# A change to a kernel

A Trainium2 kernel in Tile. Each change is traced through the code before it is run; then its result is given, and at the end why.

## The inputs

From the reference program:

~~~python
D_MODEL = 1024
BATCH = 1
SEQ = 256
DEPTH = 2
HEAD_DIM = 64
A_HEADS = 8
IDX_HEADS = 4
IDX_DIM = 64
TOPK_MAX = 256
B_HEADS = 4
B_VDIM = 2 * HEAD_DIM
D_A = A_HEADS * HEAD_DIM
D_B = B_HEADS * B_VDIM
FFN_HIDDEN = -(-8 * D_MODEL // (3 * 256)) * 256
ROPE_THETA = 10000.0
EPS = 1e-6
DENSE_Q_BLOCK = 128
SPARSE_Q_BLOCK = 32
POS_OFFSET_MAX = 4096
IN_WIDTHS = (D_A, D_A, D_A,
             IDX_HEADS * IDX_DIM, IDX_DIM, IDX_HEADS,
             B_HEADS * 2 * HEAD_DIM, B_HEADS * 2 * HEAD_DIM, D_B,
             2 * D_MODEL)
D_IN = sum(IN_WIDTHS)
kernel_name = "hybrid_dsa_diffattn_gated_swiglu"
_drawn_inputs = setup_inputs
def setup_inputs(seed: int = 0) -> dict:
    key = jax.random.key(seed)
    ks = jax.random.split(key, 20)
    f32 = jnp.float32
    def dense(k, shape, fan_in):
        return jax.random.normal(k, shape, f32) * (fan_in ** -0.5)
    def gain(k, shape):
        return 1.0 + 0.02 * jax.random.normal(k, shape, f32)
    x = jax.random.normal(ks[0], (BATCH, SEQ, D_MODEL), f32)
    offset = jax.random.randint(ks[1], (BATCH, 1), 0, POS_OFFSET_MAX, dtype=jnp.int32)
    positions = (offset + jnp.arange(SEQ, dtype=jnp.int32)[None, :]).astype(jnp.int32)
    return {
        "x": x,
        "positions": positions,
        "attn_norm": gain(ks[2], (DEPTH, D_MODEL)),
        "w_in": dense(ks[3], (DEPTH, D_MODEL, D_IN), D_MODEL),
        "gate_bias": 0.1 * jax.random.normal(ks[4], (DEPTH, 2 * D_MODEL), f32),
        "a_q_norm": gain(ks[5], (DEPTH, HEAD_DIM)),
        "a_k_norm": gain(ks[6], (DEPTH, HEAD_DIM)),
        "idx_k_norm": gain(ks[7], (DEPTH, IDX_DIM)),
        "b_q_norm": gain(ks[8], (DEPTH, HEAD_DIM)),
        "b_k_norm": gain(ks[9], (DEPTH, HEAD_DIM)),
        "diff_lambda": 0.1 * jax.random.normal(ks[10], (DEPTH, 4, HEAD_DIM), f32),
        "b_subln": gain(ks[11], (DEPTH, B_VDIM)),
        "w_up_a": dense(ks[12], (DEPTH, D_A, D_MODEL), D_A),
        "w_up_b": dense(ks[13], (DEPTH, D_B, D_MODEL), D_B),
        "w_out": dense(ks[14], (DEPTH, D_MODEL, D_MODEL), D_MODEL),
        "ffn_norm": gain(ks[15], (DEPTH, D_MODEL)),
        "w_ffn_in": dense(ks[16], (DEPTH, D_MODEL, 2 * FFN_HIDDEN), D_MODEL),
        "w_ffn_out": dense(ks[17], (DEPTH, FFN_HIDDEN, D_MODEL), FFN_HIDDEN),
    }
def setup_inputs(seed=0):
    import zlib
    import numpy as np
    out = dict(_drawn_inputs(seed))
    spreads = {}
    factors = {'a_q_norm': 8.0,
     'a_k_norm': 8.0,
     'idx_k_norm': 3.534,
     'b_q_norm': 3.821,
     'b_k_norm': 3.76,
     'b_subln': 3.839}
    for name, (base, spread) in spreads.items():
        noise = np.random.default_rng([zlib.crc32(name.encode()), seed]).standard_normal(out[name].shape)
        drawn = base * np.exp(spread * noise) if base else spread * noise
        out[name] = __import__('jax').numpy.asarray(drawn.astype(out[name].dtype))
    for name, factor in factors.items():
        out[name] = (out[name] * factor).astype(out[name].dtype)
    return out
~~~

## The kernel

This version passes the check below. Parts that the changes do not touch are left out, as marked.

~~~python
import math
from contextlib import ExitStack
import numpy as np
import concourse.bass as bass
import concourse.tile as tile
from concourse import mybir
from concourse._compat import with_exitstack
F32 = mybir.dt.float32
F32R = mybir.dt.float32r
I32 = mybir.dt.int32
AF = mybir.ActivationFunctionType
ALU = mybir.AluOpType
AX = mybir.AxisListType
PSUM = bass.MemoryType.PSUM
P = 128
S = 256
D = 1024
DEPTH = 2
NT = S // P
FF = 2816
NFO = FF // 256
TAIL = 2
EPS = 1e-6
TOPK = S // 4
NEG = -1.0e30
MARK = -3.0e38
CUT = -1.0e37
A_Q, A_K, A_V = 0, 512, 1024
IDX = 1536
IDXW = 256 + 64 + 4
B_Q, B_K, B_V = IDX + IDXW, IDX + IDXW + 512, IDX + IDXW + 1024
GATE = IDX + IDXW + 1536
CONST = P + 8 + NT + 32
LAM_INIT = [0.8 - 0.6 * math.exp(-0.3 * l) for l in range(DEPTH)]
KIND = {"aq": 0, "ak": 1, "ik": 2, "bq": 3, "bk": 4}
RING = 4
RAWS = 4
T2K = 17
STEPS_A = (4, 6, 7, 10, 12, 13)
STEPS_B = (2, 3, 4, 6, 7, 8)
A_AT, B_AT = (1, 8), (1, 3)
QK_T, IX_T, SC_AT = 4, 4, 1
TOP_AT = (1, 4)
MT_AT, FI_AT = 3, 3
QUAD_AT = (2, 2)
WO = ((0, 0, 0), (0, 1, 0), (0, 0, 1), (1, 0, 0), (1, 1, 0), (0, 1, 1), (1, 0, 1), (1, 1, 1))
FFN = (("D", 2), ("Q", 3), ("D", 5), ("Q", 6), ("D", 8), ("Q", 9))
LOOK = 4
ADDED = ("q3", "q5", "q7", "q9")
PRODUCTS = ("11", "21", "fo", "T2", "T3", "T1", "fo", "T4", "22")
LOADED = {"11": "11", "T1": "12", "21": "21", "22": "22"}
FRONT = ("gA0", "ix")
BLOCKS = ("ak", "aq", "av", "bk", "gA1", "bq", "bv", "gB0", "uA", "gB1", "uB")
def unit_order():
    o = []
    def blk(n):
        o.extend([(n, 0), (n, 1)])
# ... lines 58 to 63 left out
    for kind, s in FFN:
# ... lines 65 to 69 left out
ORDER = unit_order()
PACKED = [(u[0], LOADED[u[1]]) if u[0][0] == "q" else u for u in ORDER
          if u[0] != "ix" and (u[0][0] != "q" or u[1] in LOADED)]
@with_exitstack
def tile_trunk(ctx, tc, x, wpk, widx, gnorm, gbias, gqk, dlam, subln, const, out):
    nc = tc.nc
    cp = ctx.enter_context(tc.tile_pool(name="cp", bufs=1))
    wp = ctx.enter_context(tc.tile_pool(name="wp", bufs=1))
    pp = ctx.enter_context(tc.tile_pool(name="pp", bufs=1))
    tp = ctx.enter_context(tc.tile_pool(name="tp", bufs=2))
    sp = ctx.enter_context(tc.tile_pool(name="sp", bufs=6))
    ps = ctx.enter_context(tc.tile_pool(name="ps", bufs=4, space=PSUM))
    def small(w, name, tag=None, bufs=6):
        return sp.tile([P, w], F32, name=name, tag=tag or f"s{w}", bufs=bufs)
    def t2k(shape, name, dt=F32):
        return tp.tile(shape, dt, name=name, tag="t2k", bufs=T2K)
    def b8(shape, name, dt=F32):
        return pp.tile(shape, dt, name=name, tag="b8", bufs=5)
    def bank(name):
        return ps.tile([P, 512], F32, name=name, tag="ps", bufs=8)
    seq, uidx, where = [], {}, {}
# ... lines 91 to 98 left out
    held, ready, split = {}, [], [0]
    def raw_of(u):
        if u not in held:
            src, w = where[u]
            name = "raw" + "".join(str(a) for a in u)
            if u[2] == "22":
                raw = pp.tile([P, 2048], F32, name=name, tag="yT", bufs=1)
            else:
                raw = wp.tile([P, 2048], F32, name=name, tag="raw", bufs=RAWS)[:, :2 * w]
            for j in range(2):
                nc.sync.dma_start(raw[:, j * w:j * w + w], src[j])
            held[u] = raw
        return held[u]
    def new_ready(i):
        assert len(ready) == i
        ready.append([wp.tile([P, 2048], F32R, name=f"w{h}{i}", tag="w" + h, bufs=RING) for h in "hl"])
        return ready[i]
    def split_half(parts=1, between=None):
        n = split[0]
        split[0] += 1
        i, j = divmod(n, 2)
        hi, lo = ready[i] if j else new_ready(i)
        raw = raw_of(seq[i])
        w = raw.shape[-1] // 2
        m = w // parts
        for k in range(parts):
            c = slice(j * w + k * m, j * w + (k + 1) * m)
            nc.scalar.activation(hi[:, c], raw[:, c], AF.Copy)
            nc.vector.tensor_tensor(lo[:, c], raw[:, c], hi[:, c].bitcast(F32), ALU.subtract)
            if k == 0 and between:
                between()
    def ensure(k):
        while split[0] < 2 * min(k + 1, len(seq)):
            split_half()
    stage = {}
    diffs = {}
    def more(to, l, name, x):
        src, w = where[l, name, x]
        for j in range(2):
            nc.gpsimd.dma_start(to[:, j * w:j * w + w], src[j], accum_op=ALU.add)
    def sums(n):
        l, name, i = seq[n]
        D = diffs.setdefault((l, name), {})
        def B(x):
            return raw_of((l, name, x))
# ... lines 144 to 157 left out
    def high(n):
        u = seq[n]
        raw = diffs[u[:2]][u[2]] if str(u[2])[0] == "T" else raw_of(u)
        hi = new_ready(n)[0]
        m = 1 if u[1][0] == "q" and u[2][0] == "T" else 2
        w = 2048 // m
        for k in range(m):
            nc.scalar.activation(hi[:, k * w:k * w + w], raw[:, k * w:k * w + w], AF.Copy)
        stage["raw", n] = raw
    def low(n):
        nc.vector.tensor_tensor(ready[n][1], stage.pop(("raw", n)), ready[n][0].bitcast(F32), ALU.subtract)
        split[0] += 2
    def staged(k, end):
        for fn, m in ((high, k), (low, k - 1), (sums, k + 1)):
            n = max(stage.get(fn, 0), split[0] // 2)
            while n <= min(m, end):
                fn(n)
                n += 1
            stage[fn] = n
    def unit(l, name, i, kc, w):
        u = uidx[(l, name, i)]
        ensure(u)
        return [a[:, :kc * w].rearrange("p (a b) -> p a b", a=kc) for a in ready[u]]
    clock = {"q": 0, "n": 0}
    pend = []
    def later(d, fn):
        clock["n"] += 1
        pend.append((clock["q"] + d, clock["n"], fn))
    def tick():
        clock["q"] += 1
        while True:
            due = sorted([p for p in pend if p[0] <= clock["q"]], key=lambda p: p[:2])
            if not due:
                return
            pend.remove(due[0])
            due[0][2]()
    def thread(steps, start):
        for i, s in steps:
            later(start + i, s)
    def mm3(acc, stat, mov, first, last, more=False):
        (sh, sl), (mh, ml) = stat, mov
        nc.tensor.matmul(acc, lhsT=sh, rhs=mh, start=first, stop=False, skip_group_check=more)
        nc.tensor.matmul(acc, lhsT=sh, rhs=ml, start=False, stop=False, skip_group_check=more)
        nc.tensor.matmul(acc, lhsT=sl, rhs=mh, start=False, stop=last, skip_group_check=more)
    def tok(xT, kc, t):
        return [a[:, kc, t * P:(t + 1) * P] for a in xT]
    def transposes(b, src, chunks):
        for j, c in enumerate(chunks):
            nc.tensor.transpose(b[:, j * P:(j + 1) * P], src[:, c * P:(c + 1) * P], ident)
    xs = [cp.tile([P, D], F32, name=f"x{t}") for t in range(NT)]
    cst = cp.tile([P, CONST + 2 * P], F32, name="cst")
    ident, gcol, posi, ivf = [cst[:, a:b] for a, b in ((0, P), (P, P + 8), (P + 8, P + 8 + NT), (P + 8 + NT, CONST))]
    cb = cst[:, CONST:]
    mhalf = cp.tile([P, 8], F32, name="mhalf")
    nc.gpsimd.memset(mhalf, -0.5)
    def load_x(t, c):
        cs = slice(512 * c, 512 * c + 512)
        nc.sync.dma_start(xs[t][:, cs], x[0, t * P:(t + 1) * P, cs])
    def row(src, r, c, name):
        a = t2k([P, 512], name)
        nc.sync.dma_start(a, src[r:r + 1, 512 * c:512 * c + 512].to_broadcast([P, 512]))
        return a
    def gain_row(r, name):
        return [row(gnorm, r, c, f"{name}{c}") for c in range(2)]
    junk = cp.tile([P, D], F32, name="junk")
    def rsqrt(dst, mean, more=None):
        if more is None:
            nc.gpsimd.tensor_scalar(dst, mean, EPS, None, ALU.add)
        else:
            nc.gpsimd.tensor_scalar(dst, mean, more, EPS, ALU.add, ALU.add)
        nc.gpsimd.tensor_tensor(dst, dst, mhalf[:, :dst.shape[-1]], ALU.pow)
    def hilo(dh, dl_, src):
        nc.scalar.activation(dh, src, AF.Copy)
        nc.vector.tensor_tensor(dl_, src, dh.bitcast(F32), ALU.subtract)
    def heads(v, n):
        return v.rearrange("p (h d) -> p h d", h=n)
    def halves(v):
        return v.rearrange("p h (two d) -> p h two d", two=2)
    def new_norm(name, g):
        return {"h": {}, "g": g, "name": name, "ss": {},
                "T": (b8([P, 8, S], name + "Th", F32R), b8([P, 8, S], name + "Tl", F32R))}
    def norm_half(N, t, c):
        if t not in N["ss"]:
            N["ss"][t] = small(2, f"{N['name']}ss{t}")
        cs = slice(512 * c, 512 * c + 512)
        nc.scalar.activation(junk[:, :512], xs[t][:, cs], AF.Square, scale=1.0 / 32, accum_out=N["ss"][t][:, c:c + 1])
    rows = {}
    def row_factors(N, t):
        rows[t] = N["r", t], small(1, f"{N['name']}e{t}", "e", 4)
        nc.gpsimd.tensor_scalar(rows[t][1], N["r", t], 0.125, None, ALU.mult)
    def norm_sum(N, t):
        N["r", t] = r = small(1, f"{N['name']}r{t}")
        ss = N["ss"][t]
        rsqrt(r, ss[:, 0:1], ss[:, 1:2])
    def norm_scale(N, t):
        r = N["r", t]
        for c in range(2):
            cs = slice(512 * c, 512 * c + 512)
            N["h"][t, c] = t2k([P, 512], f"{N['name']}h{t}{c}")
            nc.vector.scalar_tensor_tensor(N["h"][t, c], xs[t][:, cs], r, N["g"][c], ALU.mult, ALU.mult)
    def gain_only(N, t, c):
        cs = slice(512 * c, 512 * c + 512)
        N["h"][t, c] = t2k([P, 512], f"{N['name']}h{t}{c}")
        nc.vector.tensor_tensor(N["h"][t, c], xs[t][:, cs], N["g"][c], ALU.mult)
    def norm_T(N, t, *gs):
        banks = []
        for g in gs or range(2):
            b = bank(f"{N['name']}T{t}{g}")
            transposes(b, N["h"][t, g], range(4))
            hilo(*[a[:, 4 * g:4 * g + 4, t * P:(t + 1) * P] for a in N["T"]], heads(b, 4))
            banks.append(b)
        return banks
    def keep_quarters(N, banks):
        N["f"] = [t2k([P, 512], f"{N['name']}f{g}") for g in range(2)]
        for f, b in zip(N["f"], banks):
            nc.scalar.activation(f, b, AF.Copy)
    def quarter_sums(N, banks):
        name = N["name"]
        f1, f2 = N["f"]
        tiles = [b8([P, 4, 4, P], f"{name}S{h}", F32R) for h in "hl"]
        N["S"] = [[a[:, i] for a in tiles] for i in range(4)]
        s1, s2, s3, s4 = [t2k([P, 512], f"{name}s{i}") for i in range(4)]
        nc.scalar.activation(s4, banks[1], AF.Copy)
        nc.vector.tensor_tensor(s1, s4, banks[0], ALU.subtract)
        nc.vector.tensor_tensor(s3, f1, banks[0], ALU.subtract)
        nc.vector.scalar_tensor_tensor(s2, s1, -1.0, f1, ALU.mult, ALU.subtract)
        nc.vector.scalar_tensor_tensor(s4, f2, -1.0, s2, ALU.mult, ALU.subtract)
        for i, v in ((0, s1), (3, s4), (1, s2), (2, s3)):
            hilo(*N["S"][i], heads(v, 4))
    def consts_in(l):
        gq = t2k([P, 512], f"gq{l}")[:, :320].rearrange("p (a b) -> p a b", a=5)
        nc.sync.dma_start(gq, gqk[l:l + 1, :].to_broadcast([P, 320]).rearrange("p (a b) -> p a b", a=5))
        sb = cp.tile([P, 1], F32, name=f"sb{l}")
        nc.sync.dma_start(sb, subln[l:l + 1, :].rearrange("o p -> p o"))
        dl = t2k([P, 512], f"dl{l}")
        nc.sync.dma_start(dl[:, :256], dlam[l:l + 1, :].to_broadcast([P, 256]))
        return gq, dl, sb
    early = ctx.enter_context(ExitStack())
    early.enter_context(tc.manual_schedule(engines={mybir.EngineType.DVE, mybir.EngineType.Activation}))
    nc.scalar.dma_start(cst[:, :CONST], const[:, :CONST])
    load_x(0, 0)
    raw_of(seq[0])
    load_x(1, 0)
    load_x(0, 1)
# ... lines 302 to 310 left out
    for _ in range(3):
        nc.tensor.matmul(warm[:, :256], lhsT=idle[:, :P], rhs=idle[:, :256], start=True, stop=True)
    NA = new_norm("a0", None)
# ... lines 314 to 317 left out
    MAGIC = 12582912.0
    posf = cp.tile([P, NT], F32, name="posf")
    pl = cp.tile([P, NT, 2, 64], F32, name="plain")
# ... lines 321 to 326 left out
        av, kv, rv = [a.rearrange("p (t two d) -> p two t d", t=NT, two=2) for a in (ang, k, r)]
# ... lines 328 to 330 left out
        for j, turn in ((0, 0.25), (1, 0.0)):
# ... lines 332 to 340 left out
    def sines(r):
        nc.scalar.activation(pl[:, :, :, 32:], r.rearrange("p (t two d) -> p t two d", t=NT, two=2), AF.Sin)
        nc.gpsimd.tensor_copy(pl[:, :, 0, :32], pl[:, :, 0, 32:])
        nc.gpsimd.tensor_scalar(pl[:, :, 1, :32], pl[:, :, 1, 32:], -1.0, None, ALU.mult)
    turns = angles()
    def layer_consts(l, gq, dl, sb):
        nc.gpsimd.tensor_scalar(sb, sb, 1.0 - LAM_INIT[l], None, ALU.mult)
        tabs = []
        for t in range(NT):
            cg = pp.tile([P, 5, 64], F32, name=f"cg{l}{t}", tag=f"cg{t}")
            sg = pp.tile([P, 5, 64], F32, name=f"sg{l}{t}", tag=f"sg{t}")
            nc.gpsimd.tensor_tensor(cg, gq, plain[t][:, 0:1, :].to_broadcast([P, 5, 64]), ALU.mult)
            gv = gq.rearrange("p a (two d) -> p a two d", two=2)
            for half in range(2):
                nc.gpsimd.tensor_tensor(
                    sg[:, :, 32 * half:32 * half + 32], gv[:, :, 1 - half, :],
                    plain[t][:, 1:2, 32 * half:32 * half + 32].to_broadcast([P, 5, 32]), ALU.mult)
            tabs.append((cg, sg))
        dv = dl[:, :256].rearrange("p (a two d) -> p a two d", a=2, two=2)
        pr = heads(dl[:, 256:384], 2)
        nc.vector.tensor_tensor(pr, dv[:, :, 0, :], dv[:, :, 1, :], ALU.mult)
        e2 = cp.tile([P, 2], F32, name=f"e2{l}")
        nc.vector.tensor_reduce(e2, pr, AX.X, ALU.add)
        nlam = cp.tile([P, 1], F32, name=f"nlam{l}")
        def lam():
            tc.keep_in_program_order(nc.scalar.activation(e2, e2, AF.Exp))
            nc.vector.tensor_tensor(nlam, e2[:, 1:2], e2[:, 0:1], ALU.subtract)
            nc.vector.tensor_scalar(nlam, nlam, -LAM_INIT[l], None, ALU.add)
        return tabs, sb, nlam, lam
    lays = [None, None]
    def rope(dst, src, cg, sg, n, name):
        b = t2k([P, 512], name + "b")[:, :n * 64]
        nc.vector.tensor_tensor(dst, src, cg[:, None, :].to_broadcast([P, n, 64]), ALU.mult)
        nc.vector.tensor_tensor(halves(heads(b, n)), halves(src)[:, :, ::-1, :],
                                halves(sg[:, None, :].to_broadcast([P, n, 64])), ALU.mult)
        nc.vector.tensor_tensor(dst, dst, heads(b, n), ALU.add)
    def qk_finish(acc, l, t, kind, dst, rq=None):
        name = f"{kind}{l}{t}"
        cg, sg = lays[l][0][t]
        i = KIND[kind]
        r = small(8, name + "r") if rq is None else rq
        rt, r8 = rows[t]
        for h in range(8):
            nc.scalar.activation(junk[:, 64 * h:64 * h + 64], acc[:, 64 * h:64 * h + 64], AF.Square, scale=r8,
                                 accum_out=r[:, h:h + 1])
        rsqrt(r, r)
        if rq is None:
            nc.vector.tensor_scalar(r, r, rt, None, ALU.mult)
            src = t2k([P, 512], name + "xn")
            nc.vector.tensor_tensor(heads(src, 8), heads(acc, 8), r[:, :, None].to_broadcast([P, 8, 64]), ALU.mult)
        else:
            src = acc
            nc.vector.tensor_scalar(r, r, rt, 0.125, ALU.mult, ALU.mult)
        q = t2k([P, 512], name + "q")
        rope(heads(q, 8), heads(src, 8), cg[:, i, :], sg[:, i, :], 8, name)
        def fin():
            b = bank(name + "T")
            transposes(b, q, range(4))
            nc.scalar.activation(dst(), heads(b, 4), AF.Copy)
        later(QK_T, fin)
    def idx_finish(acc, l, t, I):
        name = f"ix{l}{t}"
        cg, sg = lays[l][0][t]
        iw = I["iw"][t]
        rt, r8 = rows[t]
        nc.vector.tensor_scalar(iw, acc[:, 320:324], rt, rt, ALU.mult, ALU.mult)
        r = small(1, name + "r")
        nc.scalar.activation(junk[:, :64], acc[:, 256:320], AF.Square, scale=r8, accum_out=r)
        rsqrt(r, r)
        q = t2k([P, 512], name + "q")
        rope(heads(q[:, :256], 4), heads(acc[:, :256], 4), plain[t][:, 0, :], plain[t][:, 1, :], 4, name)
        kn = q[:, 384:448]
        nc.vector.tensor_scalar(kn, acc[:, 256:320], r, rt, ALU.mult, ALU.mult)
        rope(heads(q[:, 256:320], 1), heads(kn, 1), cg[:, 2, :], sg[:, 2, :], 1, name + "k")
        nc.vector.tensor_copy(q[:, 320:384], q[:, 256:320])
        def fin():
            b = bank(name + "T")
            transposes(b, q, range(3))
            nc.scalar.activation(I["iqT"][t], heads(b[:, :256], 2), AF.Copy)
            nc.scalar.activation(I["ikT"][:, t * P:(t + 1) * P], b[:, 256:384], AF.Copy)
            later(SC_AT, lambda: indexer(l, t, I))
        later(IX_T, fin)
    def indexer(l, t, I):
        K = (t + 1) * P
        o = S - K
        name = f"sc{l}{t}"
        iqT, ikT, iw, nb = I["iqT"][t], I["ikT"], I["iw"][t], I["nb"][t]
        w = nb[:, :K]
        d = [bank(f"{name}d{j}") for j in range(2)]
        for pr in range(2):
            for j in range(2):
                nc.tensor.matmul(d[j][:, pr * S:pr * S + K], lhsT=iqT[64 * j:64 * j + 64, pr, :],
                                 rhs=ikT[64 * j:64 * j + 64, :K], start=True, stop=True)
        for j in range(2):
            rd = t2k([P, 512], f"{name}r{j}")
            dv = heads(d[j], 2)[:, :, :K]
            rv = heads(rd, 2)[:, :, :K]
            nc.scalar.activation(rv, dv, AF.Relu, scale=0.0625)
            for pr in range(2):
                prev = cb[:, o:o + K] if pr == 0 and j == 0 else w
                nc.vector.scalar_tensor_tensor(w, rv[:, pr, :], iw[:, 2 * pr + j:2 * pr + j + 1], prev,
                                               ALU.mult, ALU.add)
        def topk():
            for _ in range(TOPK // 8):
                m8 = small(8, name + "m8", "m8", 2)
                nc.vector.max(m8, w)
                nc.vector.match_replace(w, m8, w, MARK)
            nc.vector.tensor_scalar(w, w, CUT, NEG, ALU.is_gt, ALU.mult)
            if t == 0:
                nc.vector.tensor_tensor(w, w, cb[:, o:o + K], ALU.min)
        later(TOP_AT[t], topk)
    def qk(st, name, qT, kT, c, K):
        st["d"] = [bank(f"{name}l{j}") for j in range(2)]
        for i in range(2):
            for j in range(2):
                nc.tensor.matmul(st["d"][j][:, i * S:i * S + K], lhsT=qT[64 * j:64 * j + 64, c + i, :],
                                 rhs=kT[64 * j:64 * j + 64, c + i, :K], start=True, stop=True)
    def exps(st, name, c, K, bias, s, rq):
        i = c % 2
        m = t2k([P, 512], name + "m")
        mx = small(2, name + "x", "mx")
        for j in range(2):
            nc.vector.tensor_tensor_reduce(m[:, j * S:j * S + K], st["d"][j][:, i * S:i * S + K], bias, 1.0, MARK,
                                           ALU.add, ALU.max, accum_out=mx[:, j:j + 1])
        r = rq[:, 2 * c:2 * c + 2]
        nc.vector.scalar_tensor_tensor(mx, mx, -1.0, r, ALU.mult, ALU.mult)
        for j in range(2):
            nc.scalar.activation(m[:, j * S:j * S + K], m[:, j * S:j * S + K], AF.Exp, bias=mx[:, j:j + 1],
                                 scale=r[:, j:j + 1], accum_out=s[:, j:j + 1])
        return m
    def pair_steps(STEPS, st, first, exp_fn, T_fn, pv_fn, fin):
        return [
            (0, lambda: (first(), st["qk"](0), exp_fn(0), exp_fn(1))),
            (STEPS[0], lambda: T_fn(0)),
            (STEPS[1], lambda: (T_fn(1), pv_fn(0))),
            (STEPS[2], lambda: (st["qk"](2), exp_fn(2), exp_fn(3), pv_fn(1))),
            (STEPS[3], lambda: T_fn(2)),
            (STEPS[4], lambda: (T_fn(3), pv_fn(2))),
            (STEPS[5], lambda: (pv_fn(3), fin())),
        ]
    def attn_a(l, t, q, kT, v, nb, yT, rq):
        K = (t + 1) * P
        n = t + 1
        st = {"e": {}, "eT": {}}
        def first():
            st["pv"] = bank(f"Apv{l}{t}")
            st["s"] = small(8, f"As{l}{t}", "As", 2)
        st["qk"] = lambda c: qk(st, f"A{l}{t}{c}", q[t], kT, c, K)
        def exp_fn(c):
            st["e"][c] = exps(st, f"A{l}{t}{c}", c, K, nb[:, :K], st["s"][:, 2 * c:2 * c + 2], rq)
        def T_fn(c):
            b = bank(f"A{l}{t}{c}T")
            e = st["e"].pop(c)
            for j in range(2):
                for k in range(n):
                    nc.tensor.transpose(b[:, (n * j + k) * P:(n * j + k + 1) * P],
                                        e[:, j * S + k * P:j * S + k * P + P], ident)
            eT = t2k([P, 512], f"A{l}{t}{c}eT")
            nc.scalar.activation(eT[:, :2 * K], b[:, :2 * K], AF.Copy)
            st["eT"][c] = eT
        def pv_fn(c):
            eT = st["eT"].pop(c)
            for j in range(2):
                h = 2 * c + j
                for k in range(n):
                    nc.tensor.matmul(st["pv"][:, 64 * h:64 * h + 64],
                                     lhsT=eT[:, (n * j + k) * P:(n * j + k + 1) * P],
                                     rhs=v[:, k, 64 * h:64 * h + 64], start=(k == 0), stop=(k == n - 1))
        def fin():
            r = small(8, f"Ar{l}{t}")
            nc.vector.reciprocal(r, st["s"])
            y = t2k([P, 512], f"Ay{l}{t}")
            nc.vector.tensor_tensor(heads(y, 8), heads(st["pv"], 8), r[:, :, None].to_broadcast([P, 8, 64]), ALU.mult)
            def yt():
                b = bank(f"AyT{l}{t}")
                transposes(b, y, range(4))
                hilo(*[a[:, :, t * P:(t + 1) * P] for a in yT], heads(b, 4))
            later(2, yt)
        return pair_steps(STEPS_A, st, first, exp_fn, T_fn, pv_fn, fin)
    def attn_b(l, t, q, kT, v, yT, rq):
        K = (t + 1) * P
        n = t + 1
        o = S - K
        st = {"e": {}, "eT": {}}
        _, sb, nlam, _ = lays[l]
        def first():
            st["pv"] = bank(f"Bpv{l}{t}")
            st["s"] = small(8, f"Bs{l}{t}", "As", 2)
            st["r"] = small(8, f"Br{l}{t}", "Br", 2)
        st["qk"] = lambda c: qk(st, f"B{l}{t}{c}", q[t], kT, c, K)
        def exp_fn(h):
            name = f"B{l}{t}{h}"
            s = st["s"][:, 2 * h:2 * h + 2]
            r = st["r"][:, 2 * h:2 * h + 2]
            e = exps(st, name, h, K, cb[:, o:o + K], s, rq)
            nc.vector.reciprocal(r, s)
            cf = small(1, name + "c", "cf")
            nc.vector.scalar_tensor_tensor(cf, r[:, 1:2], nlam, s[:, 0:1], ALU.mult, ALU.mult)
            nc.vector.scalar_tensor_tensor(e[:, :K], e[:, S:S + K], cf, e[:, :K], ALU.mult, ALU.add)
            st["e"][h] = e
        def T_fn(h):
            b = bank(f"B{l}{t}{h}T")
            transposes(b, st["e"].pop(h), range(n))
            eT = t2k([P, 512], f"B{l}{t}{h}eT")
            nc.scalar.activation(eT[:, :K], b[:, :K], AF.Copy)
            st["eT"][h] = eT
        def pv_fn(h):
            eT = st["eT"].pop(h)
            for k in range(n):
                nc.tensor.matmul(st["pv"][:, P * h:P * h + P], lhsT=eT[:, k * P:(k + 1) * P],
                                 rhs=v[:, k, P * h:P * h + P], start=(k == 0), stop=(k == n - 1))
        def fin():
            name = f"Bf{l}{t}"
            ss = small(4, name + "ss")
            for h in range(4):
                nc.scalar.activation(junk[:, P * h:P * h + P], st["pv"][:, P * h:P * h + P], AF.Square,
                                     accum_out=ss[:, h:h + 1])
            r1 = st["r"].rearrange("p (h c) -> p h c", c=2)[:, :, 0]
            w = small(4, name + "w")
            nc.vector.scalar_tensor_tensor(w, ss, 1.0 / P, r1, ALU.mult, ALU.mult)
            nc.vector.tensor_tensor(w, w, r1, ALU.mult)
            rsqrt(w, w)
            nc.vector.tensor_tensor(w, w, r1, ALU.mult)
            y = t2k([P, 512], name + "y")
            nc.vector.tensor_tensor(heads(y, 4), heads(st["pv"], 4), w[:, :, None].to_broadcast([P, 4, P]), ALU.mult)
            def yt():
                b = bank(name + "T")
                transposes(b, y, range(4))
                yh, yl = [a[:, :, t * P:(t + 1) * P] for a in yT]
                nc.scalar.activation(yh, heads(b, 4), AF.Copy, scale=sb)
                nc.vector.scalar_tensor_tensor(yl, heads(b, 4), sb, yh.bitcast(F32), ALU.mult, ALU.subtract)
            later(3, yt)
        return pair_steps(STEPS_B, st, first, exp_fn, T_fn, pv_fn, fin)
    def by_tok(acc, xT, t, W, k0, nk, first, last):
        for kc in range(nk):
            mm3(acc, tok(xT, k0 + kc, t), [a[:, kc, :] for a in W], first and kc == 0, last and kc == nk - 1)
    def tok_block(l, name, xT, t, evac, ncol=512, mid=None):
        acc = bank(f"{name}{l}{t}")
        for half in range(2):
            by_tok(acc[:, :ncol], xT, t, unit(l, name, half, 4, ncol), 4 * half, 4, half == 0, half == 1)
            if half == 1:
                evac(acc)
            if ncol == 512 or half == 1:
                tick()
            if half == 0 and mid:
                mid()
    def first_block(name, xT, evacs):
        acc = [bank(f"{name}0{t}") for t in range(NT)]
        def part(half, t, k0=0, nk=4):
            W = [heads(a, 4)[:, k0:k0 + nk] for a in ready[half]]
            first, last = half == 0 and k0 == 0, half == 1 and k0 + nk == 4
            by_tok(acc[t], xT, t, W, 4 * half + k0, nk, first, last)
            if last:
                evacs[t](acc[t])
            if k0 + nk == 4:
                tick()
        def trans(t, g):
            b = [bank(f"a0T{t}{g}{i}") for i in range(2)]
            for c in range(4):
                transposes(b[c % 2][:, c // 2 * P:], xs[t], [4 * g + c])
            return t, g, b
        def chunk(d, c):
            t, g, b = d
            hi, lo = [a[:, 4 * g + c, t * P:(t + 1) * P] for a in NA["T"]]
            b, gain = b[c % 2][:, c // 2 * P:c // 2 * P + P], gcol[:, 4 * g + c:4 * g + c + 1]
            nc.scalar.activation(hi, b, AF.Copy, scale=gain)
            nc.vector.scalar_tensor_tensor(lo, b, gain, hi.bitcast(F32), ALU.mult, ALU.subtract)
        def halves_with(d):
            chunk(d, 0)
            split_half(parts=2, between=lambda: chunk(d, 1))
            chunk(d, 2)
            split_half(parts=2, between=lambda: chunk(d, 3))
        def squares(t):
            NA["ss"][t] = small(2, f"a0ss{t}")
            nc.scalar.activation(junk, xs[t], AF.Square, scale=1.0 / 32, accum_out=NA["ss"][t][:, :1])
            NA["r", t] = small(1, f"a0r{t}")
            rsqrt(NA["r", t], NA["ss"][t][:, :1])
            row_factors(NA, t)
        def chunks(d):
            for c in range(4):
                chunk(d, c)
# ... lines 622 to 632 left out
        for _ in range(2):
# ... lines 634 to 636 left out
        for _ in range(2):
            split_half()
        lays[0] = layer_consts(0, *C0)
        early.close()
        part(1, 0, 2, 2)
        part(1, 1)
    def ups(l, g, yT, evac):
        for t in range(NT):
            for c in range(2):
                acc = bank(f"{g}{l}{c}{t}")
                by_tok(acc, yT, t, unit(l, g, c, 4, 512), 0, 4, True, True)
                evac(c, t, acc)
                tick()
    for l in range(DEPTH):
        xT = NA["T"]
        I = {"iqT": [pp.tile([P, 2, P], F32, name=f"iqT{l}{t}", tag=f"iqT{t}") for t in range(NT)],
             "ikT": pp.tile([P, S], F32, name=f"ikT{l}", tag="ikT"),
             "iw": [cp.tile([P, 4], F32, name=f"iw{l}{t}") for t in range(NT)],
             "nb": [pp.tile([P, S], F32, name=f"nb{l}{t}", tag=f"nb{t}") for t in range(NT)]}
        KV = [b8([P, 2, 1024], f"KV{i}{l}") for i in range(2)]
        K8 = [a[:, 0].rearrange("p (c k) -> p c k", c=4) for a in KV]
        V8 = [a[:, 1].rearrange("p (t d) -> p t d", t=NT) for a in KV]
        Q = {"aq": {}, "bq": {}}
        def q_dst(kind, t):
            def f():
                Q[kind][t] = t2k([P, 4, P], f"{kind}T{l}{t}")
                return Q[kind][t]
            return f
        def k_dst(i, t):
            return lambda: K8[i][:, :, t * P:(t + 1) * P]
        def k_fin(kind, i, t):
            return lambda acc: qk_finish(acc, l, t, kind, k_dst(i, t))
        RQ = {(kind, t): cp.tile([P, 8], F32, name=f"rq{kind}{l}{t}") for kind in ("aq", "bq") for t in range(NT)}
        def q_fin(kind, t):
            return lambda acc: qk_finish(acc, l, t, kind, q_dst(kind, t), RQ[kind, t])
        def v_fin(i, t):
            return lambda acc: nc.scalar.activation(V8[i][:, t, :], acc, AF.Copy, scale=rows[t][0])
        gA, gB, yA, yB, mT = [], [], [], [], []
        cols = [slice(512 * c, 512 * c + 512) for c in range(2)]
        def y_tiles(n):
            both = pp.tile([P, 2, 4, S], F32R, name=f"{n}{l}", tag="yT", bufs=1)
            return [both[:, i] for i in range(2)]
        def up_a(c, t, acc):
            nc.vector.tensor_tensor(gA[0][:, t, cols[c]], acc, gA[0][:, t, cols[c]], ALU.mult)
        def up_b(c, t, acc):
            m = t2k([P, 512], f"m{l}{c}{t}")
            nc.vector.tensor_tensor(m, acc, gB[0][:, t, cols[c]], ALU.mult)
            nc.vector.tensor_tensor(m, m, gA[0][:, t, cols[c]], ALU.add)
            def fin():
                b = bank(f"mT{l}{c}{t}")
                transposes(b, m, range(4))
                hilo(*[a[:, 4 * c:4 * c + 4, t * P:(t + 1) * P] for a in mT], heads(b, 4))
            later(MT_AT, fin)
        gb = {}
        def g_fin(g, c, t):
            G = gA if g == "gA" else gB
            if not G:
                G.append(b8([P, NT, D], f"{g}{l}"))
            if t == 0:
                gb[g, c] = row(gbias, l, 2 * (g == "gB") + c, f"{g}{l}{c}b")
            def f(acc):
                nc.vector.scalar_tensor_tensor(G[0][:, t, cols[c]], acc, rows[t][0], gb[g, c], ALU.mult, ALU.add)
                if c == 1 and t == 1:
                    nc.scalar.activation(G[0], G[0], AF.Sigmoid)
            return f
        fins = {"ix": lambda t: lambda acc: idx_finish(acc, l, t, I),
                "ak": lambda t: k_fin("ak", 0, t), "bk": lambda t: k_fin("bk", 1, t),
                "aq": lambda t: q_fin("aq", t), "bq": lambda t: q_fin("bq", t),
                "av": lambda t: v_fin(0, t), "bv": lambda t: v_fin(1, t)}
        def block(name, t, mid=None):
            fin = g_fin(name[:2], int(name[2]), t) if name[0] == "g" else fins[name](t)
            tok_block(l, name, xT, t, fin, IDXW if name == "ix" else 512, mid)
            if name == "av" and t == 0:
                yA.extend(y_tiles("yA"))
                for i in range(NT):
                    thread(attn_a(l, i, Q["aq"], K8[0], V8[0], I["nb"][i], yA, RQ["aq", i]), A_AT[i])
            if name == "bv" and t == 0:
                lays[l][3]()
                for i in range(NT):
                    thread(attn_b(l, i, Q["bq"], K8[1], V8[1], yB, RQ["bq", i]), B_AT[i])
# ... lines 717 to 735 left out
        NF = new_norm(f"f{l}", gain_row(DEPTH + l, f"gf{l}"))
        wacc = {}
        for n, (c, k, t) in enumerate(WO):
            if n == 7:
                keep_quarters(NF, norm_T(NF, 0))
            if k == 0:
                wacc[c, t] = bank(f"wo{l}{c}{t}")
            by_tok(wacc[c, t], mT, t, unit(l, "wo", 2 * c + k, 4, 512), 4 * k, 4, k == 0, k == 1)
            if k == 1:
                cs = slice(512 * c, 512 * c + 512)
                nc.vector.tensor_tensor(xs[t][:, cs], xs[t][:, cs], wacc[c, t], ALU.add)
                norm_half(NF, t, c)
                if c == 1:
                    norm_sum(NF, t)
                    norm_scale(NF, t)
            tick()
        fT = NF["T"]
        aT = {}
        if l + 1 < DEPTH:
# ... lines 755 to 770 left out
        def fi_fin(s, t, acc):
            g = t2k([P, 512], f"sg{l}{s}{t}")
            nc.scalar.activation(g[:, :S], acc[:, :S], AF.Silu)
            nc.vector.tensor_tensor(g[:, S:], g[:, :S], acc[:, S:], ALU.mult)
            later(FI_AT, lambda: hidden_T(s, t, g, range(2, 4)))
        last = l + 1 == DEPTH
        def fo_part(s, t, c, a=0, b=512):
            W = unit(l, "fo", s, 2, D)
# ... lines 779 to 786 left out
            if end:
                cs = slice(512 * c + a, 512 * c + b)
                nc.vector.tensor_tensor(xs[t][:, cs], xs[t][:, cs], facc[t, c][:, a:b], ALU.add)
        def slab(s, t, mid=None):
            tok_block(l, f"fi{s}", fT, t, lambda acc: fi_fin(s, t, acc), mid=mid)
        fo_next = [0]
        def ahead(name, i):
            staged(uidx[l, name, i] + LOOK, uidx[l, "fo", NFO - 1])
        def fo_all():
            s = fo_next[0]
            fo_next[0] += 1
            for t in range(NT):
                for c in range(2):
                    fo_part(s, t, c)
                tick()
                if t == 0:
                    ahead("fo", s)
        def dense(s):
            acc = [bank(f"fi{s}{l}{t}") for t in range(NT)]
            for half in range(2):
                for t in range(NT):
                    by_tok(acc[t], fT, t, unit(l, f"fi{s}", half, 4, 512), 4 * half, 4, half == 0, half == 1)
                    if half == 1:
                        fi_fin(s, t, acc[t])
                    tick()
                ahead(f"fi{s}", half)
        def quad(s):
            name = f"{l}{s}"
            def A(t, g):
                return [a[:, 4 * g:4 * g + 4, t * P:(t + 1) * P] for a in fT]
            S1, S2, S3, S4 = NF["S"]
            def product(acc, stat, n, first, fins=()):
                W = unit(l, f"q{s}", n, 4, 512)
                for kc in range(4):
                    mm3(acc, [a[:, kc, :] for a in stat], [w[:, kc, :] for w in W],
                        first and kc == 0, kc == 3, not first)
                for fin in fins:
                    fin()
                tick()
                ahead(f"q{s}", n)
            G, U = [[t2k([P, 512], f"{n}{t}{name}") for t in range(NT)] for n in "gu"]
            def copied(to, p):
                return lambda: nc.scalar.activation(to, p, AF.Copy)
            def plus(to, p):
                return lambda: nc.vector.tensor_tensor(to, to, p, ALU.add)
            def silu(t):
                return lambda: nc.scalar.activation(G[t], G[t], AF.Silu)
            def gated(t, up):
                def f():
                    nc.vector.scalar_tensor_tensor(U[t], up, -1.0, G[t], ALU.mult, ALU.mult)
                    later(QUAD_AT[t], lambda: hidden_T(s, t, U[t], range(4)))
                return f
            X = bank(f"qX{name}")
            product(X, A(0, 0), "11", True, [copied(G[0], X)])
            Y = bank(f"qY{name}")
            product(Y, A(0, 1), "21", True, [plus(G[0], Y), silu(0)])
            fo_all()
            product(X, S2, "T2", False, [copied(G[1], X)])
            Z = bank(f"qZ{name}")
            product(Z, S3, "T3", True)
            product(X, S1, "T1", False, [copied(U[1], X), plus(U[1], Z)])
            fo_all()
            product(Z, A(1, 1), "T4", False, [plus(G[1], Z), silu(1), gated(1, U[1])])
            product(X, S4, "22", False, [gated(0, X)])
        slab(0, 0)
        slab(1, 0, mid=lambda: quarter_sums(NF, norm_T(NF, 1)))
        with tc.manual_schedule(engines={mybir.EngineType.DVE, mybir.EngineType.Activation}):
            for i in range(2):
                slab(i, 1, mid=lambda: ahead(f"fi{i}", 0))
                ahead(f"fi{i}", 1)
            for kind, s in FFN:
                if kind == "Q":
                    quad(s)
                else:
                    dense(s)
                    if fo_next[0]:
                        fo_all()
            fo_all()
        if l + 1 < DEPTH:
            NA = new_norm(f"a{l + 1}", gain_row(l + 1, f"ga{l + 1}"))
        for t in range(NT):
# ... lines 868 to 888 left out
    def lay(w):
        return w.reshape(2, w.shape[0] // (2 * P), P, w.shape[1]).transpose(0, 2, 1, 3).reshape(2, P, -1)
# ... lines 891 to 912 left out
def kernel(x, positions, attn_norm, w_in, gate_bias, a_q_norm, a_k_norm, idx_k_norm, b_q_norm, b_k_norm,
# ... lines 914 to 937 left out
    aps = {k: nc.dram_tensor(k, v.shape, mybir.dt.from_np(v.dtype), kind="ExternalInput").ap()
           for k, v in arrays.items()}
    out = nc.dram_tensor("out", (1, S, D), F32, kind="ExternalOutput").ap()
    with tile.TileContext(nc) as tc:
        with tc.manual_schedule(engines={mybir.EngineType.PE, mybir.EngineType.Pool}):
            tile_trunk(tc, out=out, **aps)
    r = run_bass_kernel_spmd(nc, [arrays], core_ids=[0])
    return r.results[0]["out"]
~~~

## The check

Each version is built for the chip and then run in the instruction-level simulator with its race detector on. The run must end, and the outputs must be finite and agree with the reference within bounds. A version can fail by a data race, a semaphore race, a deadlock, NaN or inf, wrong values, a read of memory that it has not written, or a refusal by the build. The simulator fills memory that was never written with NaN and refuses most reads of bytes that still belong to an earlier tile. Tile gives a tile its slot at its first write; tiles of one tag take their slots in the order in which the code first writes them, while other ready work may be reordered; a deadlock over slots is found when the kernel is built.

## Change 1, to the kernel above

~~~diff
--- before.py
+++ after.py
@@ -1,5 +1,4 @@
 import math
-from contextlib import ExitStack
 import numpy as np
 import concourse.bass as bass
 import concourse.tile as tile
@@ -39,8 +38,8 @@
 STEPS_A = (4, 6, 7, 10, 12, 13)
 STEPS_B = (2, 3, 4, 6, 7, 8)
 A_AT, B_AT = (1, 8), (1, 3)
-QK_T, IX_T, SC_AT = 4, 4, 1
-TOP_AT = (1, 4)
+TURN, QK_T, IX_T, SC_AT = 2, 2, 4, 1
+TOP_AT = (0, 4)
 MT_AT, FI_AT = 3, 3
 QUAD_AT = (2, 2)
 WO = ((0, 0, 0), (0, 1, 0), (0, 0, 1), (1, 0, 0), (1, 1, 0), (0, 1, 1), (1, 0, 1), (1, 1, 1))
@@ -127,9 +126,33 @@
             nc.vector.tensor_tensor(lo[:, c], raw[:, c], hi[:, c].bitcast(F32), ALU.subtract)
             if k == 0 and between:
                 between()
+    owed = []
+    def split_high():
+        n = split[0]
+        split[0] += 1
+        i, j = divmod(n, 2)
+        hi, lo = ready[i] if j else new_ready(i)
+        raw = raw_of(seq[i])
+        w = raw.shape[-1] // 2
+        c = slice(j * w, (j + 1) * w)
+        nc.scalar.activation(hi[:, c], raw[:, c], AF.Copy)
+        owed.append((i, lo[:, c], raw[:, c], hi[:, c].bitcast(F32)))
+    def pay(keep=0):
+        while len(owed) > keep:
+            nc.vector.tensor_tensor(*owed.pop(0)[1:], ALU.subtract)
     def ensure(k):
         while split[0] < 2 * min(k + 1, len(seq)):
-            split_half()
+            split_high()
+        if owed and owed[0][0] <= k:
+            pay()
+    base = [0]
+    steady = [False]
+    def advance():
+        if steady[0]:
+            room = 2 * min(base[0] + RING, len(seq)) - split[0]
+            for _ in range(2 if room > 3 else min(room, 1)):
+                split_high()
+            pay(1)
     stage = {}
     diffs = {}
     def more(to, l, name, x):
@@ -188,7 +211,7 @@
         while True:
             due = sorted([p for p in pend if p[0] <= clock["q"]], key=lambda p: p[:2])
             if not due:
-                return
+                return advance()
             pend.remove(due[0])
             due[0][2]()
     def thread(steps, start):
@@ -292,8 +315,6 @@
         dl = t2k([P, 512], f"dl{l}")
         nc.sync.dma_start(dl[:, :256], dlam[l:l + 1, :].to_broadcast([P, 256]))
         return gq, dl, sb
-    early = ctx.enter_context(ExitStack())
-    early.enter_context(tc.manual_schedule(engines={mybir.EngineType.DVE, mybir.EngineType.Activation}))
     nc.scalar.dma_start(cst[:, :CONST], const[:, :CONST])
     load_x(0, 0)
     raw_of(seq[0])
@@ -363,7 +384,7 @@
         nc.vector.tensor_reduce(e2, pr, AX.X, ALU.add)
         nlam = cp.tile([P, 1], F32, name=f"nlam{l}")
         def lam():
-            tc.keep_in_program_order(nc.scalar.activation(e2, e2, AF.Exp))
+            nc.scalar.activation(e2, e2, AF.Exp)
             nc.vector.tensor_tensor(nlam, e2[:, 1:2], e2[:, 0:1], ALU.subtract)
             nc.vector.tensor_scalar(nlam, nlam, -LAM_INIT[l], None, ALU.add)
         return tabs, sb, nlam, lam
@@ -384,20 +405,22 @@
             nc.scalar.activation(junk[:, 64 * h:64 * h + 64], acc[:, 64 * h:64 * h + 64], AF.Square, scale=r8,
                                  accum_out=r[:, h:h + 1])
         rsqrt(r, r)
-        if rq is None:
-            nc.vector.tensor_scalar(r, r, rt, None, ALU.mult)
-            src = t2k([P, 512], name + "xn")
-            nc.vector.tensor_tensor(heads(src, 8), heads(acc, 8), r[:, :, None].to_broadcast([P, 8, 64]), ALU.mult)
-        else:
-            src = acc
-            nc.vector.tensor_scalar(r, r, rt, 0.125, ALU.mult, ALU.mult)
-        q = t2k([P, 512], name + "q")
-        rope(heads(q, 8), heads(src, 8), cg[:, i, :], sg[:, i, :], 8, name)
-        def fin():
-            b = bank(name + "T")
-            transposes(b, q, range(4))
-            nc.scalar.activation(dst(), heads(b, 4), AF.Copy)
-        later(QK_T, fin)
+        def turn():
+            if rq is None:
+                nc.vector.tensor_scalar(r, r, rt, None, ALU.mult)
+                src = t2k([P, 512], name + "xn")
+                nc.vector.tensor_tensor(heads(src, 8), heads(acc, 8), r[:, :, None].to_broadcast([P, 8, 64]), ALU.mult)
+            else:
+                src = acc
+                nc.vector.tensor_scalar(r, r, rt, 0.125, ALU.mult, ALU.mult)
+            q = t2k([P, 512], name + "q")
+            rope(heads(q, 8), heads(src, 8), cg[:, i, :], sg[:, i, :], 8, name)
+            def fin():
+                b = bank(name + "T")
+                transposes(b, q, range(4))
+                nc.scalar.activation(dst(), heads(b, 4), AF.Copy)
+            later(QK_T, fin)
+        later(TURN, turn)
     def idx_finish(acc, l, t, I):
         name = f"ix{l}{t}"
         cg, sg = lays[l][0][t]
@@ -431,24 +454,25 @@
             for j in range(2):
                 nc.tensor.matmul(d[j][:, pr * S:pr * S + K], lhsT=iqT[64 * j:64 * j + 64, pr, :],
                                  rhs=ikT[64 * j:64 * j + 64, :K], start=True, stop=True)
+        rds = [t2k([P, 512], f"{name}r{j}") for j in range(2)]
         for j in range(2):
-            rd = t2k([P, 512], f"{name}r{j}")
-            dv = heads(d[j], 2)[:, :, :K]
-            rv = heads(rd, 2)[:, :, :K]
-            nc.scalar.activation(rv, dv, AF.Relu, scale=0.0625)
-            for pr in range(2):
-                prev = cb[:, o:o + K] if pr == 0 and j == 0 else w
-                nc.vector.scalar_tensor_tensor(w, rv[:, pr, :], iw[:, 2 * pr + j:2 * pr + j + 1], prev,
-                                               ALU.mult, ALU.add)
-        def topk():
-            for _ in range(TOPK // 8):
+            nc.scalar.activation(heads(rds[j], 2)[:, :, :K], heads(d[j], 2)[:, :, :K], AF.Relu, scale=0.0625)
+        def weigh():
+            for j in range(2):
+                for pr in range(2):
+                    prev = cb[:, o:o + K] if pr == 0 and j == 0 else w
+                    nc.vector.scalar_tensor_tensor(w, heads(rds[j], 2)[:, pr, :K], iw[:, 2 * pr + j:2 * pr + j + 1],
+                                                   prev, ALU.mult, ALU.add)
+        def select():
+            for _ in range(2):
                 m8 = small(8, name + "m8", "m8", 2)
                 nc.vector.max(m8, w)
                 nc.vector.match_replace(w, m8, w, MARK)
+        def mask():
             nc.vector.tensor_scalar(w, w, CUT, NEG, ALU.is_gt, ALU.mult)
             if t == 0:
                 nc.vector.tensor_tensor(w, w, cb[:, o:o + K], ALU.min)
-        later(TOP_AT[t], topk)
+        thread(((0, weigh), *((i + TOP_AT[t], select) for i in range(TOPK // 16)), (TOPK // 16 + TOP_AT[t], mask)), 1)
     def qk(st, name, qT, kT, c, K):
         st["d"] = [bank(f"{name}l{j}") for j in range(2)]
         for i in range(2):
@@ -484,7 +508,7 @@
         st = {"e": {}, "eT": {}}
         def first():
             st["pv"] = bank(f"Apv{l}{t}")
-            st["s"] = small(8, f"As{l}{t}", "As", 2)
+            st["s"] = small(8, f"As{l}{t}", "As", 4)
         st["qk"] = lambda c: qk(st, f"A{l}{t}{c}", q[t], kT, c, K)
         def exp_fn(c):
             st["e"][c] = exps(st, f"A{l}{t}{c}", c, K, nb[:, :K], st["s"][:, 2 * c:2 * c + 2], rq)
@@ -525,7 +549,7 @@
         _, sb, nlam, _ = lays[l]
         def first():
             st["pv"] = bank(f"Bpv{l}{t}")
-            st["s"] = small(8, f"Bs{l}{t}", "As", 2)
+            st["s"] = small(8, f"Bs{l}{t}", "As", 4)
             st["r"] = small(8, f"Br{l}{t}", "Br", 2)
         st["qk"] = lambda c: qk(st, f"B{l}{t}{c}", q[t], kT, c, K)
         def exp_fn(h):
@@ -533,11 +557,13 @@
             s = st["s"][:, 2 * h:2 * h + 2]
             r = st["r"][:, 2 * h:2 * h + 2]
             e = exps(st, name, h, K, cb[:, o:o + K], s, rq)
-            nc.vector.reciprocal(r, s)
-            cf = small(1, name + "c", "cf")
-            nc.vector.scalar_tensor_tensor(cf, r[:, 1:2], nlam, s[:, 0:1], ALU.mult, ALU.mult)
-            nc.vector.scalar_tensor_tensor(e[:, :K], e[:, S:S + K], cf, e[:, :K], ALU.mult, ALU.add)
             st["e"][h] = e
+            def rest():
+                nc.vector.reciprocal(r, s)
+                cf = small(1, name + "c", "cf")
+                nc.vector.scalar_tensor_tensor(cf, r[:, 1:2], nlam, s[:, 0:1], ALU.mult, ALU.mult)
+                nc.vector.scalar_tensor_tensor(e[:, :K], e[:, S:S + K], cf, e[:, :K], ALU.mult, ALU.add)
+            later(1, rest)
         def T_fn(h):
             b = bank(f"B{l}{t}{h}T")
             transposes(b, st["e"].pop(h), range(n))
@@ -557,12 +583,17 @@
                                      accum_out=ss[:, h:h + 1])
             r1 = st["r"].rearrange("p (h c) -> p h c", c=2)[:, :, 0]
             w = small(4, name + "w")
-            nc.vector.scalar_tensor_tensor(w, ss, 1.0 / P, r1, ALU.mult, ALU.mult)
-            nc.vector.tensor_tensor(w, w, r1, ALU.mult)
-            rsqrt(w, w)
-            nc.vector.tensor_tensor(w, w, r1, ALU.mult)
             y = t2k([P, 512], name + "y")
-            nc.vector.tensor_tensor(heads(y, 4), heads(st["pv"], 4), w[:, :, None].to_broadcast([P, 4, P]), ALU.mult)
+            def mean():
+                nc.vector.scalar_tensor_tensor(w, ss, 1.0 / P, r1, ALU.mult, ALU.mult)
+                nc.vector.tensor_tensor(w, w, r1, ALU.mult)
+                rsqrt(w, w)
+            def scaled():
+                nc.vector.tensor_tensor(w, w, r1, ALU.mult)
+                nc.vector.tensor_tensor(heads(y, 4), heads(st["pv"], 4), w[:, :, None].to_broadcast([P, 4, P]),
+                                        ALU.mult)
+            later(1, mean)
+            later(2, scaled)
             def yt():
                 b = bank(name + "T")
                 transposes(b, y, range(4))
@@ -637,10 +668,11 @@
         for _ in range(2):
             split_half()
         lays[0] = layer_consts(0, *C0)
-        early.close()
+        steady[0] = True
         part(1, 0, 2, 2)
         part(1, 1)
     def ups(l, g, yT, evac):
+        base[0] = uidx[l, g, 0]
         for t in range(NT):
             for c in range(2):
                 acc = bank(f"{g}{l}{c}{t}")
@@ -704,6 +736,7 @@
                 "aq": lambda t: q_fin("aq", t), "bq": lambda t: q_fin("bq", t),
                 "av": lambda t: v_fin(0, t), "bv": lambda t: v_fin(1, t)}
         def block(name, t, mid=None):
+            base[0] = uidx[l, name, 0]
             fin = g_fin(name[:2], int(name[2]), t) if name[0] == "g" else fins[name](t)
             tok_block(l, name, xT, t, fin, IDXW if name == "ix" else 512, mid)
             if name == "av" and t == 0:
@@ -736,6 +769,7 @@
         NF = new_norm(f"f{l}", gain_row(DEPTH + l, f"gf{l}"))
         wacc = {}
         for n, (c, k, t) in enumerate(WO):
+            base[0] = uidx[l, "wo", 0 if n < 3 else 1 if n < 6 else 2]
             if n == 7:
                 keep_quarters(NF, norm_T(NF, 0))
             if k == 0:
@@ -747,7 +781,7 @@
                 norm_half(NF, t, c)
                 if c == 1:
                     norm_sum(NF, t)
-                    norm_scale(NF, t)
+                    later(2, lambda t=t: norm_scale(NF, t))
             tick()
         fT = NF["T"]
         aT = {}
@@ -848,20 +882,24 @@
             fo_all()
             product(Z, A(1, 1), "T4", False, [plus(G[1], Z), silu(1), gated(1, U[1])])
             product(X, S4, "22", False, [gated(0, X)])
+        base[0] = uidx[l, "fi0", 0]
         slab(0, 0)
         slab(1, 0, mid=lambda: quarter_sums(NF, norm_T(NF, 1)))
-        with tc.manual_schedule(engines={mybir.EngineType.DVE, mybir.EngineType.Activation}):
-            for i in range(2):
-                slab(i, 1, mid=lambda: ahead(f"fi{i}", 0))
-                ahead(f"fi{i}", 1)
-            for kind, s in FFN:
-                if kind == "Q":
-                    quad(s)
-                else:
-                    dense(s)
-                    if fo_next[0]:
-                        fo_all()
-            fo_all()
+        ensure(uidx[l, "fi1", 1])
+        steady[0] = False
+        for i in range(2):
+            slab(i, 1, mid=lambda: ahead(f"fi{i}", 0))
+            ahead(f"fi{i}", 1)
+        for kind, s in FFN:
+            if kind == "Q":
+                quad(s)
+            else:
+                dense(s)
+                if fo_next[0]:
+                    fo_all()
+        fo_all()
+        base[0] = uidx[l, "fo", NFO - TAIL]
+        steady[0] = True
         if l + 1 < DEPTH:
             NA = new_norm(f"a{l + 1}", gain_row(l + 1, f"ga{l + 1}"))
         for t in range(NT):
@@ -939,7 +977,8 @@
            for k, v in arrays.items()}
     out = nc.dram_tensor("out", (1, S, D), F32, kind="ExternalOutput").ap()
     with tile.TileContext(nc) as tc:
-        with tc.manual_schedule(engines={mybir.EngineType.PE, mybir.EngineType.Pool}):
+        with tc.manual_schedule(engines={mybir.EngineType.PE, mybir.EngineType.Pool, mybir.EngineType.DVE,
+                                         mybir.EngineType.Activation}):
             tile_trunk(tc, out=out, **aps)
     r = run_bass_kernel_spmd(nc, [arrays], core_ids=[0])
     return r.results[0]["out"]
~~~

### Trace

1. Hunks in order.
- `early`/`ExitStack` go, and DVE and Activation join PE and Pool in one outer `manual_schedule`, so all four engines run in program order.
- `TURN, QK_T = 2, 2` replaces `QK_T = 4`; `TOP_AT` becomes (0, 4).
- `split_high`/`pay` put the two halves of a weight split apart: ACT writes `hi` (tag `wh`), DVE later writes `lo` (tag `wl`). `ensure`, `advance`, `base`, `steady` drive them, and `tick` ends in `advance()`.
- `lam` loses its order wrapper.
- `qk_finish` moves the DVE part to `turn`, holding the PSUM `acc` longer.
- `indexer` becomes `weigh`, four `select`s and `mask`, with two t2k tiles `rds`.
- `As` goes from 2 to 4 slots of 32 B per partition.
- `attn_b` gets `rest`, `mean`, `scaled`.
- `base[0]` is set in `ups`, `block`, WO and before `slab(0, 0)`; `norm_scale` moves by 2 ticks; `steady` is off during the FFN.

2. Does `split_high` overwrite a weight slot still needed? `room = 2 * min(base[0] + RING, len(seq)) - split[0]` lets splitting reach unit base+3, whose slot in a ring of 4 held unit base-1.
- In a block, base is its first unit for both t, so base-1 belongs to an earlier block if blocks run name by name.
- WO: n=0..2 use units 0, 1, 0 with base 0; n=3..5 use 2, 3, 1 with base 1; n=6,7 use 2, 3 with base 2. Unit 0 was last read at n=2 and unit 1 at n=5, so each base is exact.
- `slab(0,0)` and `slab(1,0)`: base fi0,0 reaches fi1,1, four units, all kept.

3. Is `lo` paid before a matmul reads it? `unit` calls `ensure(u)`; `if owed and owed[0][0] <= k: pay()` empties the list, and `owed` is ascending. `raw` i+4 needs raw i paid; i is at most base-1, already used and therefore paid. Closed.

4. Handing over to `staged`: `split[0]//2` needs an even count and nothing owed. `ensure(uidx[l, "fi1", 1])` splits to exactly 2*(fi1,1 + 1), the ceiling from step 2, and pays all; `steady[0] = False` stops `advance`. `new_ready(n)` then sees `len(ready) == n`.
At the end, `fo_all` runs 2+1+2+1... : Q3 does fo 0,1; D5 does 2; Q6 3,4; D8 5; Q9 6,7; the last call 8. With NFO 11 and TAIL 2, `uidx[l, "fo", NFO - TAIL]` is fo 9, the first unit unused. Ahead of fo 8 by LOOK 4, `low` has reached fo 10 if the fo units adjoin. The next two units take the slots of fo 7 and fo 8, or of whatever preceded fo 9, all consumed. In the last layer a room of 0 makes an empty range.

5. `qk_finish`: TURN + QK_T = 4, the old total. aq t=1 evacuates at clock c; `fin` runs at c+4. `av` t=0 ends at c+3 and starts thread A0 at c+4, which needs only `q[0]`. A1 starts seven ticks later. `rq` is scaled at c+2. `rt, r8` and `cg, sg` are captured at evacuation. `acc` survives only to the next block's first tick, one extra bank of eight. Closed.

6. Top-k: TOPK is 64, so `TOPK // 16` = 4 selects of two rounds make the old eight. With ix t=0 evacuating at X: fin X+4, indexer X+5, weigh and first select X+6 (weigh has the lower number and runs first), mask X+10. For t=1: indexer X+6, weigh X+7, selects X+11..X+14, mask X+15. Through ak, aq and av t=0, A0 begins at X+13 and A1 at X+20. Both masks come earlier. `rds` is written by both Relus before `weigh` reads it.

7. `attn_b`: exps at 0, `rest` at 1, `T_fn(0)` at 2; exps at 4, `rest` at 5, `T_fn(2)` at 6. After `fin`, `mean` is at +1, `scaled` at +2, `yt` at +3. `rsqrt` on Pool sits between `mean` and `scaled`, with Tile's semaphores. Every producer is traced first. Four `As` slots cover A1 overlapping B0 and B1.

8. `norm_scale(NF, 0)` is queued at n=4 and runs at the tick of n=5; `norm_T(NF, 0)` is at n=7. For t=1 it runs at the first tick of `slab(0, 0)`, before `norm_T(NF, 1)` inside `slab(1, 0)`. Fine.

9. Can strict DVE order deadlock on a slot? Tag `b8` has 5: NA's two, `gA`, KV0, KV1. `gB` is the sixth and must take KV0. Counting ticks from the end of av t=0: bk ends at 6, gA1 10, bq 14, bv 18, so `gB`'s first write is traced at clock 19. A1 starts at 8, and its last read of KV0, `pv_fn(3)`, is at 21. DVE therefore stops at the `gB` write until PE reaches clock 21.
Does PE need later DVE work before that? At 20, A1's `T_fn(3)` reads an `e` made at 15, and B0's `T_fn(1)` reads an `e` finished by `rest` at 18. gB0 t=1 uses weights paid for t=0. ACT's copies need only t2k slots: about 12 live of 17. Stuck banks are two `pv`, gB0's `acc` and the next one, four of eight. ACT splits need slots of units before gB0, already read.
At 21 the sort `(due, number)` puts A1's step before B1's `T_fn(0)`, which does wait for DVE's `rest` traced at 20. A1's `pv_fn(3)` is issued first, KV0 frees, DVE resumes. The stall is finite.

10. Tag `yT`, one slot: uA ends at 26; yB's first write is B0's `yt` at 17+8+3 = 28. B1's `yt` falls at 30, before uB reads t=1. `mT` takes KV1's slot and NA's, free by 27 and 30. No cycle appears.

11. The order of layer 1's FRONT blocks lies in left-out lines. If gA0 and ix alternate by t, base at ix would let a split wait for gA0's t=1 matmuls; whether that closes a cycle depends on where those lines put NA's transposes. It stays open and is not counted as a fault.

12. The riskiest access is `gB`'s first write into KV0's slot with DVE in order; `sorted(..., key=lambda p: p[:2])` closes it by placing A1's last step ahead of B1's. Pass is the forecast, with a deadlock over slots as the main alternative.

Verdict before the run: it passes the check (chance of passing: 75 in 100).

### Result

The version passed the check.

## Why change 1 passed

A near version deadlocked:

~~~text
DeadlockException: Deadlock detected!
Tile Bs01_1396 (needed by I-1409, InstActivation from kernel.py::492) is waiting for a slot of tag 'As' of pool 'sp' (bufs=2); all of that tag's slots are held by As01_1020, Bs00_1323.
Tile raw0uB0_1721 (needed by I-1722, InstDMACopy from kernel.py::108) is waiting for a slot of tag 'raw' of pool 'wp' (bufs=4); all of that tag's slots are held by raw0gB10_1597, raw0gB11_1633, raw0uA0_1420, raw0uA1_1466.
If the tiles on a line above must be live at the same time, raise bufs= for their tag or give some of them another tag.
  line 979, in kernel: with tile.TileContext(nc) as tc:
~~~

From that version to this one:

~~~diff
--- before.py
+++ after.py
@@ -509,5 +509,5 @@
         def first():
             st["pv"] = bank(f"Apv{l}{t}")
-            st["s"] = small(8, f"As{l}{t}", "As", 2)
+            st["s"] = small(8, f"As{l}{t}", "As", 4)
         st["qk"] = lambda c: qk(st, f"A{l}{t}{c}", q[t], kT, c, K)
         def exp_fn(c):
@@ -550,5 +550,5 @@
         def first():
             st["pv"] = bank(f"Bpv{l}{t}")
-            st["s"] = small(8, f"Bs{l}{t}", "As", 2)
+            st["s"] = small(8, f"Bs{l}{t}", "As", 4)
             st["r"] = small(8, f"Br{l}{t}", "Br", 2)
         st["qk"] = lambda c: qk(st, f"B{l}{t}{c}", q[t], kT, c, K)
~~~

The easiest place to break was tag "As". From the end of `av` t=0 at clock 0, A1 starts at 8 and reads its sums last in `fin`'s `nc.vector.reciprocal(r, st["s"])` at 8+13=21. `B_AT = (1, 3)` starts B0 at 17 and B1 at 19. As00 ends at 14, so three tiles overlap at 19: As01, Bs00, Bs01.

With two slots, the near version stopped there: "Bs01_1396", needed by an InstActivation (likely the first Exp of B1), waits while "As01_1020, Bs00_1323" hold both. The rule comes from the code and message: Activation and DVE now issue in program order, so a blocked Exp holds up all later ACT work. B1's `rest`, at 20 on DVE, reads that Exp's sums and stands ahead of the `reciprocal` at 21 that would free As01. B0's later Exps, at 21, are behind the same ACT instruction, so Bs00 stays too. The raw0uB0 line is likely a consequence: raw tiles are freed after splits that use ACT.

`"As", 4` in both functions gives Bs01 a slot at once. The earlier kernel lived with two because neither ACT nor DVE was in program order during attention; its `early` schedule had closed.

On a chip. No chip run of this version is shown, and a pass in the simulator leaves that open.

The trace in hindsight. The forecast was right. Step 7 decided it, with "Four `As` slots cover A1 overlapping B0 and B1", but it did not work out that two slots deadlock, and step 12 ranked the `gB` write riskiest instead; the message lists no b8 tile. Step 9's "about 12 live of 17" was an estimate, not a count. Steps 4, 6, 9 and 10, and the clock numbers above, assumed unit and block orders that are left out, and step 11 rested on them openly. The pass settles step 11's doubt about the FRONT blocks and step 9's about KV0's slot at build time for this program.

To carry over. When an engine is put into program order, count for each small tag the tiles live at once on the tick clock, and check whether a first write that must wait stands ahead of the instruction that would free a slot.
